# A change to a kernel

A Trainium2 kernel in raw Bass. Each change is traced through the code before it is run; then its result is given, and at the end why.

## The inputs

From the reference program:

~~~python
D_MODEL = 1024
BATCH = 1
SEQ = 512
DEPTH = 2
N_MEM = 256
EPS = 1e-6
D_MIX = D_MODEL
MLA_HEADS = 8
MLA_NOPE = 64
MLA_ROPE = 32
MLA_V = 64
Q_LORA = 256
KV_LORA = 128
ROPE_THETA = 10000.0
Q_BLOCK = 128
MLA_WIDTH = MLA_HEADS * MLA_V
SG_HEADS = 8
SG_WIDTH = D_MIX - MLA_WIDTH
SG_HEAD_DIM = SG_WIDTH // SG_HEADS
CHUNK = 128
MEM_HEADS = 4
MEM_HEAD_DIM = D_MODEL // MEM_HEADS
D_FF = 2816
CONV_W = 3
IN_COLS = Q_LORA + KV_LORA + MLA_ROPE + 2 * SG_WIDTH
kernel_name = "hybrid_mla_gmlp_memory_convffn_encoder"
_drawn_inputs = setup_inputs
def setup_inputs(seed: int = 0) -> dict:
    key = jax.random.key(seed)
    ks = jax.random.split(key, 32)
    def nrm(k, shape, scale):
        return jax.random.normal(k, shape, jnp.float32) * scale
    def gain(k, shape):
        return 1.0 + 0.02 * jax.random.normal(k, shape, jnp.float32)
    L = DEPTH
    x = nrm(ks[0], (BATCH, SEQ, D_MODEL), 1.0)
    mem = nrm(ks[1], (BATCH, N_MEM, D_MODEL), 1.0)
    positions = (jnp.arange(SEQ, dtype=jnp.int32)[None, :]
                 + jax.random.randint(ks[2], (BATCH, 1), 0, 4096, dtype=jnp.int32))
    return {
        "x": x,
        "mem": mem,
        "positions": positions,
        "norm_mix_g": gain(ks[3], (L, D_MODEL)),
        "w_in": nrm(ks[4], (L, D_MODEL, IN_COLS), D_MODEL ** -0.5),
        "q_norm_g": gain(ks[5], (L, Q_LORA)),
        "w_uq": nrm(ks[6], (L, Q_LORA, MLA_HEADS * (MLA_NOPE + MLA_ROPE)), Q_LORA ** -0.5),
        "kv_norm_g": gain(ks[7], (L, KV_LORA)),
        "w_ukv": nrm(ks[8], (L, KV_LORA, MLA_HEADS * (MLA_NOPE + MLA_V)), KV_LORA ** -0.5),
        "sg_ln_g": gain(ks[9], (L, SG_WIDTH)),
        "sg_ln_b": nrm(ks[10], (L, SG_WIDTH), 0.02),
        "sg_w_s": nrm(ks[11], (L, SG_HEADS, CHUNK, CHUNK), 0.5 * CHUNK ** -0.5),
        "sg_b_s": gain(ks[12], (L, SG_HEADS, CHUNK)),
        "out_norm_mla_g": gain(ks[13], (L, MLA_WIDTH)),
        "out_norm_sg_g": gain(ks[14], (L, SG_WIDTH)),
        "w_out": nrm(ks[15], (L, D_MIX, D_MODEL), D_MIX ** -0.5),
        "norm_mem_g": gain(ks[16], (L, D_MODEL)),
        "mem_norm_g": gain(ks[17], (L, D_MODEL)),
        "w_mq": nrm(ks[18], (L, D_MODEL, D_MODEL), D_MODEL ** -0.5),
        "w_mkv": nrm(ks[19], (L, D_MODEL, 2 * D_MODEL), D_MODEL ** -0.5),
        "w_mo": nrm(ks[20], (L, D_MODEL, D_MODEL), D_MODEL ** -0.5),
        "norm_ffn_g": gain(ks[21], (L, D_MODEL)),
        "w_up": nrm(ks[22], (L, D_MODEL, 2 * D_FF), D_MODEL ** -0.5),
        "conv_w": nrm(ks[23], (L, CONV_W, 2 * D_FF), CONV_W ** -0.5),
        "conv_b": nrm(ks[24], (L, 2 * D_FF), 0.02),
        "w_down": nrm(ks[25], (L, D_FF, D_MODEL), D_FF ** -0.5),
        "final_norm_g": gain(ks[26], (D_MODEL,)),
    }
def setup_inputs(seed=0):
    import zlib
    import numpy as np
    out = dict(_drawn_inputs(seed))
    spreads = {}
    factors = {'q_norm_g': 5.062,
     'sg_ln_g': 8.0,
     'sg_ln_b': 8.0,
     'sg_b_s': 4.974,
     'out_norm_mla_g': 3.748,
     'out_norm_sg_g': 3.893,
     'norm_mem_g': 8.0,
     'mem_norm_g': 8.0,
     'norm_ffn_g': 3.752,
     'conv_b': 3.656,
     'final_norm_g': 2.814}
    for name, (base, spread) in spreads.items():
        noise = np.random.default_rng([zlib.crc32(name.encode()), seed]).standard_normal(out[name].shape)
        drawn = base * np.exp(spread * noise) if base else spread * noise
        out[name] = __import__('jax').numpy.asarray(drawn.astype(out[name].dtype))
    for name, factor in factors.items():
        out[name] = (out[name] * factor).astype(out[name].dtype)
    return out
~~~

## The kernel

This version passes the check below. Parts that the changes do not touch are left out, as marked.

~~~python
import numpy as np
from contextlib import ExitStack
import concourse.bass as bass
from concourse import mybir
F32 = mybir.dt.float32
F32R = mybir.dt.float32r
I32 = mybir.dt.int32
ALU = mybir.AluOpType
ACT = mybir.ActivationFunctionType
AXX = mybir.AxisListType.X
P = 128
DEPTH, SEQ, D, N_MEM = 2, 512, 1024, 256
KD = D // P
TT = SEQ // P
EPS = 1e-6
HEADS, NOPE, ROPE, VD = 8, 64, 32, 64
QK = NOPE + ROPE
Q_LORA, KV_LORA = 256, 128
SG, SG_HEADS, SG_HD = 512, 8, 64
MEM_HEADS, MEM_HD = 4, 256
MT = N_MEM // P
D_FF = 2816
FT = D_FF // P
SCALE = float(QK) ** -0.5
MEM_SCALE = float(MEM_HD) ** -0.5
BLK = 1024
RAW, SPLIT = 4, 4
AHEAD = 3
B_LAT = 0
B_U = B_LAT + 4
B_WV = B_U + 4
B_V = B_WV + 2
B_HEAD = (B_WV + 1, B_V + 4, B_V + 5, B_V + 7)
B_WS = B_V + 6
B_OUT = B_V + 8
B_MK = B_OUT + 8
B_MV = B_MK + 8
B_MQ = B_MV + 8
B_MO = B_MQ + 8
B_UP = (B_MO + 8, B_MO + 8 + 24 + 12)
B_DN = (B_UP[0] + 24, B_UP[1] + 20)
GROUPS = (6, 5)
EARLY = 2
WARM = 16
BLOCKS = B_DN[1] + 10
assert BLOCKS % SPLIT == 0 and BLOCKS % RAW == 0
MIX, NQ, NKV, MLA, MTOK, MEM, FFN = range(7)
NORM_TILES = (8, 2, 1, 4, 8, 8, 8)
NORM_DIM = (D, Q_LORA, KV_LORA, HEADS * VD, D, D, D)
NORM_COLS = (SEQ, SEQ, SEQ, SEQ, N_MEM, SEQ, SEQ)
# ... lines 51 to 80 left out
        self.sem = ctx.enter_context(nc.semaphore(name))
# ... lines 82 to 84 left out
def encoder_program(nc, blocks_d, xT_d, memT_d, pos_d, par_d, ln_d, fin_d, freq_d, out_d):
    with ExitStack() as ctx:
        def sb(name, shape, dt=F32):
            return ctx.enter_context(nc.sbuf_tensor(name, shape, dt))
        def sig(name, per_layer, start=0):
            return Signal(ctx, nc, name, per_layer, start)
        x = sb("x", [P, KD, SEQ])
        h_hi = sb("h_hi", [P, KD, SEQ], F32R)
        h_lo = sb("h_lo", [P, KD, SEQ], F32R)
        raw = sb("raw", [P, RAW, BLK])
        w_hi = sb("w_hi", [P, SPLIT, BLK], F32R)
        w_lo = sb("w_lo", [P, SPLIT, BLK], F32R)
# ... lines 97 to 102 stand in the diff
        ones = sb("ones", [P, P])
        ident = sb("ident", [P, P])
        pairs = sb("pairs", [P, P])
        small = sb("small", [P, 96])
        q_hi, q_lo, k_hi, k_lo = (arena[:, 2 * i:2 * i + 2, :] for i in range(4))
        v_hi, v_lo = arena[:, 8:12, :], arena[:, 12:16, :]
        pt_hi = (arena[:, 16:20, :], h_hi[:, 0:4, :])
        pt_lo = (arena[:, 20:24, :], h_lo[:, 0:4, :])
        sv_hi, sv_lo = h_hi[:, 4:8, :], h_lo[:, 4:8, :]
        cq_hi, cq_lo = arena[:, 24:26, :], arena[:, 26:28, :]
        ckv_hi, ckv_lo = arena[:, 28:29, :], arena[:, 29:30, :]
# ... lines 114 to 145 left out
        ps = [ctx.enter_context(nc.psum_tensor(f"ps{i}", [P, SEQ], F32)) for i in range(8)]
# ... lines 147 to 153 left out
        used = sig("used", BLOCKS, SPLIT)
# ... lines 155 to 182 left out
        kpe_ready = sig("kpe_ready", 1)
        kpe_hi = sig("kpe_hi", 2)
        u_done = sig("u_done", 4)
        vg_done = sig("vg_done", 4)
        vn_done = sig("vn_done", 4)
        gated_root = sig("gated_root", 1)
        svh_done = sig("svh_done", 4)
        svl_done = sig("svl_done", 4)
        v_mm = sig("v_mm", TT - 1)
        mq_mm = sig("mq_mm", 6)
        wv_mm = sig("wv_mm", TT - 1)
# ... lines 194 to 205 stand in the diff
        exp_done = sig("exp_done", HEADS * TT)
        turned = sig("turned", HEADS * TT)
        pth_done = sig("pth_done", HEADS * TT)
        ptl_done = sig("ptl_done", HEADS * TT)
        pv_mm = sig("pv_mm", HEADS)
        rsum_done = sig("rsum_done", HEADS)
        hrec_done = sig("hrec_done", HEADS)
        spread = sig("spread", HEADS)
        o_done = sig("o_done", HEADS)
        mix_mm = sig("mix_mm", SG_HEADS // 2 - 1)
        gated = sig("gated", SG_HEADS)
# ... lines 217 to 235 left out
        oml_done = sig("oml_done", 8)
        tap1 = sig("tap1", 2 * FT)
        taps = sig("taps", 4 * FT)
        scaled = sig("scaled", 2 * FT, 8)
        silu_done = sig("silu_done", FT)
        prod_done = sig("prod_done", FT)
        fh_done = sig("fh_done", FT)
        fl_done = sig("fl_done", FT)
        dve_passed = ctx.enter_context(nc.semaphore("dve_passed"))
        pe_passed = ctx.enter_context(nc.semaphore("pe_passed"))
        N_STEP = 73
# ... lines 247 to 254 stand in the diff
        @block.sync
        def _(sp):
            sp.dma_start(mix_g[:, 0:KD], par_d[0, :, G_MIX:G_MIX + KD]).then_inc(gain_in[0], 16)
            for n in range(RAW):
                sp.dma_start(x[:, 2 * n:2 * n + 2, :], xT_d[:, 2 * n:2 * n + 2, :]).then_inc(x_in[n], 16)
                sp.dma_start(raw[:, n, :], blocks_d[n]).then_inc(raw_in[n].sem, 16)
            with sp.Fori(0, DEPTH * BLOCKS // RAW - 1) as i:
                for r in range(RAW):
                    sp.wait_ge(lo_done.sem, i * RAW + (r + 1))
                    sp.dma_start(raw[:, r, :],
                                 blocks_d[bass.ds(i * RAW + (r + RAW), 1), :, :].rearrange("a p n -> (a p) n"))\
# ... lines 266 to 271 left out
        def _(gp):
            gp.memset(ones[:, :], 1.0).then_inc(const_done, 1)
            gp.memset(ident[:, :], 0.0).then_inc(const_done, 1)
            gp.wait_ge(const_done, 2)
            gp.affine_select(out=ident[:, :], in_=ident[:, :], compare_op=ALU.not_equal, fill=1.0, base=0,
                             pattern=[[-1, P]], channel_multiplier=1).then_inc(const_done, 1)
            gp.memset(pairs[:, :], 0.0).then_inc(const_done, 1)
            gp.memset(turn_q[0:64, 0, :], 1.0).then_inc(const_done, 1)
            gp.wait_ge(const_done, 5)
            for r in (64, 96):
                for c in (64, 96):
                    gp.tensor_copy(pairs[r:r + 32, c:c + 32], ident[r:r + 32, r:r + 32]).then_inc(const_done, 1)
            def layer(l):
                def need(s, n):
                    gp.wait_ge(s.sem, s.at(l, n))
                def low(b, i=0, step=0):
                    gp.wait_ge(hi_done.sem, l * BLOCKS + i * step + (b + 1))
                    gp.tensor_tensor(w_lo[:, b % SPLIT, :], raw[:, b % RAW, :], w_hi[:, b % SPLIT, :].bitcast(F32),
                                     ALU.subtract).then_inc(lo_done.sem, 1)
                def lows(b0, n):
                    with gp.Fori(0, n // SPLIT) as i:
                        for r in range(SPLIT):
                            low(b0 + r, i, SPLIT)
                    for r in range(n // SPLIT * SPLIT, n):
                        low(b0 + r)
                def query_low(h):
# ... lines 298 to 303 stand in the diff
                        .then_inc(svl_done.sem, 1)
# ... lines 305 to 310 stand in the diff
                    if h % 2 == 1:
# ... lines 312 to 317 stand in the diff
                def mprobs(i):
                    need(mrecip_done, i + 1)
                    gp.tensor_tensor(em[:, i % 4, :], em[:, i % 4, :],
                                     rin[:, i % 4:i % 4 + 1].to_broadcast([P, N_MEM]), ALU.mult)\
                        .then_inc(mprob_done.sem, 1)
                for i in range(MEM_HEADS * TT):
                    mprobs(i)
                lows(B_MO + AHEAD, BLOCKS - (B_MO + AHEAD))
            for l in range(DEPTH):
                layer(l)
        @block.scalar
        def _(act):
            act.sem_inc(used.sem, SPLIT)
            act.dma_start(work[64:128, 2, :].bitcast(I32), pos_d.to_broadcast([2 * ROPE, SEQ])).then_inc(const_in, 16)
# ... lines 332 to 335 left out
            def hi(l, m, t, x_tiles, later=0):
# ... lines 337 to 339 left out
                act.activation(h_hi[:, t, :], x[:, t, :], ACT.Copy, scale=g).then_inc(nhi_done.sem, 1)
# ... lines 341 to 351 left out
            def layer(l):
                def need(s, n):
                    act.wait_ge(s.sem, s.at(l, n))
                def split(b, i=0, step=0):
# ... lines 356 to 358 left out
                    act.wait_ge(used.sem,
                                l * BLOCKS + i * step + (b + 1))
                    act.activation(w_hi[:, b % SPLIT, :], raw[:, r, :], ACT.Copy).then_inc(hi_done.sem, 1)
# ... lines 362 to 364 left out
                def block_used(b):
                    need(used, b + 1)
# ... lines 367 to 382 left out
                def his(m, dst, blocks={}):
                    n = NORM_COLS[m]
                    for t in range(NORM_TILES[m]):
# ... lines 386 to 388 left out
                        act.activation(dst(t), sq[:, t % 2, 0:n], ACT.Copy,
# ... lines 390 to 421 left out
                block_used(B_LAT + 3)
                for j in range(2):
                    act.activation(cq_hi[:, j, :], ps[4 + j][:, :], ACT.Copy, scale=par[:, G_Q + j:G_Q + j + 1])\
# ... lines 425 to 429 left out
                for p in range(2):
                    act.activation(k_hi[64:128, p, :], ps[7][64:128, :], ACT.Copy).then_inc(kpe_hi.sem, 1)
# ... lines 432 to 434 left out
                his(NKV, lambda t: ckv_hi[:, t, :])
# ... lines 436 to 440 left out
                ahead(B_WV)
                for t in range(TT):
                    if t < TT - 1:
                        need(wv_mm, t + 1)
                    else:
                        block_used(B_WV)
                    act.activation(v_hi[:, t, :], ps[BB[t]][:, :], ACT.Copy).then_inc(vh_done.sem, 1)
                for t in range(TT):
                    act.activation(u[:, t, :], ps[BA[t]][:, :], ACT.Gelu_apprx_tanh, scale=rs_tok[:, t:t + 1])\
                        .then_inc(u_done.sem, 1)
                ahead(B_HEAD[0])
# ... lines 452 to 463 stand in the diff
                        need(turned, i - 3)
                    act.activation(e[i % 4], ps[BS[i % 3]][:, :], ACT.Exp, bias=low_score[:, i % 4:i % 4 + 1],
                                   scale=-1.0, accum_out=hsum[:, i % 8:i % 8 + 1]).then_inc(exp_done.sem, 1)
                def turned_hi(i):
                    need(turned, i + 1)
                    h, t = divmod(i, TT)
                    if t == 0 and h >= 2:
                        need(pv_mm, h - 1)
                    act.activation(pt_hi[h % 2][:, :, P * t:P * t + P],
                                   ps[i % 2][:, :].rearrange("p (k q) -> p k q", k=TT), ACT.Copy)\
                        .then_inc(pth_done.sem, 1)
                def copy_sums(h):
# ... lines 476 to 478 left out
                    act.activation(rsum, ps[sum_bank(h)][0:64, :], ACT.Copy).then_inc(rsum_done.sem, 1)
                def square_output(t):
                    need(o_done, 2 * t + 2)
                    if t == 0:
                        need(svl_done, 4)
                    if t == 3:
                        need(add_done, ADD0[MLA] + 1)
                    act.activation(acc_o if t == 0 else sq_o[:, (t - 1) % 2, :], o_mla[:, t, :], ACT.Square)\
                        .then_inc(sq_done.sem, 1)
                def gate_turned(f):
# ... lines 489 to 497 stand in the diff
                    exps(i)
                for b in range(B_V + 1, B_V + 4):
                    ahead(b)
                for t in range(TT):
                    if t < TT - 1:
                        need(v_mm, t + 1)
                    else:
                        block_used(B_V + 3)
                    act.activation(vt[:, t, :], ps[BA[t]][:, :], ACT.Gelu_apprx_tanh, scale=rs_tok[:, t:t + 1])\
                        .then_inc(vg_done.sem, 1)
                act.preload_act_table_set("natural_log_exp_and_others")
                for i in range(HEADS * TT):
                    h, t = divmod(i, TT)
                    if i + 3 < HEADS * TT:
                        exps(i + 3)
                    turned_hi(i)
                    if t == 0 and h == 0:
                        ahead(B_HEAD[1])
                    if t == 0 and h + 2 < HEADS:
                        q_part(h + 2)
                    if (h, t) in SQUARE_STEPS:
                        square_output(SQUARE_STEPS.index((h, t)))
# ... lines 520 to 526 stand in the diff
                        ahead(B_OUT)
                    if (h, t) == ROOT_STEP:
                        small_root(1)
                    if (h, t) == GATED_ROOT:
                        small_root(2)
                    for c in SCALED_STEPS.get((h, t), ()):
                        need(gated_root, 1)
                        act.activation(u[:, c, :], u[:, c, :], ACT.Copy, scale=sm_t[:, c:c + 1])\
                            .then_inc(sg_normed.sem, 1)
                    if h == HEADS - 1:
                        gate_turned(t)
                    if (h, t) in SPLIT_STEPS:
                        g = SPLIT_STEPS.index((h, t))
                        need(vn_done, g + 1)
                        act.activation(sv_hi[:, g, :], vt[:, g, :], ACT.Copy).then_inc(svh_done.sem, 1)
# ... lines 542 to 553 left out
                def keys(g):
                    block_used(B_MK + 4 * g + 3)
                    for j in range(4):
                        act.activation(km_hi[:, 4 * g + j, :], ps[(BB, BA)[g][j]][:, 0:N_MEM], ACT.Copy)\
                            .then_inc(kmh_done.sem, 1)
                def values(g):
                    block_used(B_MV + 4 * g + 3)
                    for j in range(MT):
                        act.activation(vm_hi[:, 2 * j + g, :], ps[4 + 2 * g + j][:, :], ACT.Copy)\
                            .then_inc(vmh_done.sem, 1)
                def queries(g):
                    for j in range(4):
                        if j < 3:
                            need(mq_mm, 3 * g + j + 1)
                        else:
                            block_used(B_MQ + 4 * g + 3)
                        act.activation(qm_hi[:, 4 * g + j, :], ps[(BA, BB)[g][j]][:, :], ACT.Copy)\
# ... lines 571 to 596 left out
                def mturned_hi(i):
# ... lines 598 to 601 left out
                    act.activation(pm_hi[h % 2][:, :, P * t:P * t + P],
                                   ps[4 + i % 2][:, 0:MT * P].rearrange("p (k q) -> p k q", k=MT), ACT.Copy)\
                        .then_inc(pmh_done.sem, 1)
                def outputs(h):
                    for j in range(2):
                        need(mpv_mm, 2 * h + j + 1)
                        act.activation(qm_hi[:, 2 * h + j, :], ps[6 + j][:, :], ACT.Copy)\
# ... lines 609 to 632 left out
                def up_group(half, r, i, step):
# ... lines 634 to 651 left out
                    for j in range(2):
# ... lines 653 to 655 left out
                        act.activation(dst, conv[:, bank + 2 * j:bank + 2 * j + 1, :], ACT.Copy).then_inc(fh_done.sem, 1)
# ... lines 657 to 684 left out
        def _(dve):
# ... lines 686 to 698 left out
            def angles():
# ... lines 700 to 704 left out
                prep(dve.tensor_scalar(kt, kt, ROUND, None, ALU.subtract))
# ... lines 706 to 714 left out
            def low_and_add(l, m, t, later=0):
# ... lines 716 to 718 left out
                dve.scalar_tensor_tensor(out=h_lo[:, t, :], in0=x[:, t, :], scalar=g, in1=h_hi[:, t, :].bitcast(F32),
                                         op0=ALU.mult, op1=ALU.subtract).then_inc(nlo_done.sem, 1)
# ... lines 721 to 733 left out
            def layer_tools(l):
                count = [0]
                def need(s, n):
                    dve.wait_ge(s.sem, s.at(l, n))
# ... lines 738 to 753 left out
                def apply(m, src, hi, lo):
# ... lines 755 to 760 left out
                    for t in range(NORM_TILES[m]):
# ... lines 762 to 764 left out
                        dve.scalar_tensor_tensor(out=lo(t), in0=sq[:, t % 2, 0:n],
                                                 scalar=par[:, GAIN[m] + t:GAIN[m] + t + 1], in1=hi(t).bitcast(F32),
                                                 op0=ALU.mult, op1=ALU.subtract).then_inc(nlo_done.sem, 1)
# ... lines 768 to 773 left out
            def layer(l):
# ... lines 775 to 793 left out
                need(used, B_LAT + 4)
                dve.tensor_tensor(lat_kv, ps[6][:, :], rs, ALU.mult).then_inc(lat_done.sem, 1)
                dve.tensor_tensor(key, ps[7][64:128, :], rs[64:128, :], ALU.mult).then_inc(lat_done.sem, 1)
                for j in range(2):
                    need(nhi_done, TILE0[NQ] + j + 1)
                    need(sq_done, TILE0[NQ] + j + 1)
                    dve.scalar_tensor_tensor(out=cq_lo[:, j, :], in0=ps[4 + j][:, :], scalar=par[:, G_Q + j:G_Q + j + 1],
                                             in1=cq_hi[:, j, :].bitcast(F32), op0=ALU.mult, op1=ALU.subtract)\
# ... lines 802 to 814 left out
                for p in range(2):
                    link(dve.tensor_tensor(k_lo[64:128, p, :], ps[7][64:128, :], k_hi[64:128, p, :].bitcast(F32),
                                           ALU.subtract))
                newton(NKV, nv_kv)
                apply(NKV, lambda t: lat_kv, lambda t: ckv_hi[:, t, :], lambda t: ckv_lo[:, t, :])
                need(r0_done, WIDE[NQ] + 1)
                link(dve.tensor_tensor(rs, acc, acc, ALU.mult))
                link(dve.scalar_tensor_tensor(out=rs, in0=rs, scalar=0.5, in1=nv, op0=ALU.mult, op1=ALU.mult))
                link(dve.scalar_tensor_tensor(out=rs, in0=rs, scalar=-1.5, in1=acc, op0=ALU.add, op1=ALU.mult))
                link(dve.tensor_tensor(turn_q[:, 1, :], turn_q[:, 0, :], rs, ALU.mult))
                for t in range(TT):
                    need(vh_done, t + 1)
                    dve.tensor_tensor(v_lo[:, t, :],
                                      ps[BB[t]][:, :], v_hi[:, t, :].bitcast(F32), ALU.subtract)\
                        .then_inc(vl_done.sem, 1)
                def q_part(h):
                    need(qp_mm, h + 1)
                    if h >= 2:
# ... lines 833 to 841 stand in the diff
                    need(mm, i + 1)
                    link(dve.reduce_max(mx[:, c], scores, AXX))
                    dve.tensor_scalar(nmx[:, c], mx[:, c], minus_scale[:, i % TT:i % TT + 1], None, ALU.mult)\
                        .then_inc(done.sem, 1)
                def recip(i):
                    c = slice(i % 4, i % 4 + 1)
                    need(mexp_done, i + 1)
                    dve.reciprocal(rin[:, c], sums[:, c]).then_inc(mrecip_done.sem, 1)
                def amax(i):
                    need(score_mm, i + 1)
                    dve.tensor_reduce(low_score[:, i % 4:i % 4 + 1], ps[BS[i % 3]][:, :], AXX, ALU.min)\
                        .then_inc(nmax_done.sem, 1)
                def recip_sums(h):
                    need(exp_done, TT * h + TT)
                    c = slice(4 * (h % 2), 4 * (h % 2) + 4)
# ... lines 857 to 867 left out
                def turned_lo(i):
                    need(pth_done, i + 1)
                    h, t = divmod(i, TT)
                    c = slice(P * t, P * t + P)
                    dve.tensor_tensor(pt_lo[h % 2][:, :, c], ps[i % 2][:, :].rearrange("p (k q) -> p k q", k=TT),
                                      pt_hi[h % 2][:, :, c].bitcast(F32), ALU.subtract).then_inc(ptl_done.sem, 1)
# ... lines 874 to 877 left out
                def gated_heads(n):
                    for s in range(2 * n, 2 * n + 2):
                        if n < SG_HEADS // 2 - 1:
                            need(mix_mm, n + 1)
                        else:
                            need(used, B_WS + 1)
                        us = u[:, :, SG_HD * s:SG_HD * s + SG_HD]
                        dve.scalar_tensor_tensor(out=us, in0=ps[2][:, (s % 2) * 256:(s % 2) * 256 + 256]
                                                 .rearrange("p (c d) -> p c d", c=TT),
                                                 scalar=par[:, C_BS + s:C_BS + s + 1], in1=us,
                                                 op0=ALU.add, op1=ALU.mult).then_inc(gated.sem, 1)
                def gate_turned(f):
                    need(sgh_done, f + 1)
# ... lines 891 to 899 stand in the diff
                    h, t = divmod(i, TT)
                    if i + 4 < HEADS * TT:
# ... lines 902 to 909 stand in the diff
                    if t == 2:
                        recip_sums(h)
                    if (h, t) in ADD_STEPS:
                        add_square(ADD_STEPS.index((h, t)) + 1)
                    if (h, t) in STAT_STEPS:
                        c = STAT_STEPS.index((h, t))
                        need(vg_done, c + 1)
                        statistics(vt, c)
                        if c == TT - 1:
                            dve.tensor_scalar(sm_v, mv[:, :, 1], EPS, None, ALU.add).then_inc(s_v.sem, 1)
                    if (h, t) == NORM_STEPS[0]:
                        small_root(1)
                        need(ln_in, 16)
                    if (h, t) in NORM_STEPS:
                        g = NORM_STEPS.index((h, t))
                        link(dve.scalar_tensor_tensor(out=vt[:, g, :], in0=vt[:, g, :], scalar=mv[:, g, 0:1],
                                                      in1=ln_gb[:, 0, :], op0=ALU.subtract, op1=ALU.mult))
# ... lines 927 to 950 left out
                need(used, B_OUT + 4)
                def residual(b_last, banks, t0, tile_mm=None):
                    for j in range(4):
                        if tile_mm and j < 3:
                            need(tile_mm, j + 1)
                        elif tile_mm or j == 0:
                            need(used, b_last + 1)
# ... lines 958 to 964 left out
                def values_lo(g):
                    for j in range(MT):
                        need(vmh_done, MT * g + j + 1)
                        dve.tensor_tensor(vm_lo[:, 2 * j + g, :], ps[4 + 2 * g + j][:, :],
                                          vm_hi[:, 2 * j + g, :].bitcast(F32), ALU.subtract).then_inc(vml_done.sem, 1)
                for g in range(2):
                    for t in range(4 * g, 4 * g + 4):
                        low_and_add(l, MEM, t)
                    for j in range(4):
                        need(kmh_done, 4 * g + j + 1)
                        dve.tensor_tensor(km_lo[:, 4 * g + j, :], ps[(BB, BA)[g][j]][:, 0:N_MEM],
                                          km_hi[:, 4 * g + j, :].bitcast(F32), ALU.subtract).then_inc(kml_done.sem, 1)
# ... lines 977 to 983 left out
                def queries_lo(g):
                    for j in range(4):
                        need(qmh_done, 4 * g + j + 1)
                        dve.tensor_tensor(qm_lo[:, 4 * g + j, :], ps[(BA, BB)[g][j]][:, :],
                                          qm_hi[:, 4 * g + j, :].bitcast(F32), ALU.subtract).then_inc(qml_done.sem, 1)
# ... lines 989 to 991 left out
                def mturned_lo(i):
                    need(pmh_done, i + 1)
                    h, t = divmod(i, TT)
                    c = slice(P * t, P * t + P)
                    dve.tensor_tensor(pm_lo[h % 2][:, :, c], ps[4 + i % 2][:, 0:MT * P].rearrange("p (k q) -> p k q", k=MT),
                                      pm_hi[h % 2][:, :, c].bitcast(F32), ALU.subtract).then_inc(pml_done.sem, 1)
                def outputs(h):
                    for j in range(2):
                        need(omh_done, 2 * h + j + 1)
                        dve.tensor_tensor(qm_lo[:, 2 * h + j, :], ps[6 + j][:, :],
                                          qm_hi[:, 2 * h + j, :].bitcast(F32), ALU.subtract).then_inc(oml_done.sem, 1)
# ... lines 1003 to 1023 left out
                def up_group(half, r, i, step):
# ... lines 1025 to 1031 left out
                    def outer(j, s):
# ... lines 1033 to 1036 left out
                        dve.scalar_tensor_tensor(out=c[:, 1:SEQ], in0=a[:, 0:SEQ - 1], scalar=col(C_W0 + at),
                                                 in1=c[:, 1:SEQ], op0=ALU.mult, op1=ALU.add).then_inc(taps.sem, 1)
                        dve.wait_ge(taps.sem, l * (4 * FT) + i * (8 * step) + (2 * n + 1 + taps.start))
                        dve.scalar_tensor_tensor(out=c[:, 0:SEQ - 1], in0=a[:, 1:SEQ], scalar=col(C_W2 + at),
                                                 in1=c[:, 0:SEQ - 1], op0=ALU.mult, op1=ALU.add).then_inc(taps.sem, 1)
# ... lines 1042 to 1047 left out
                    def low(j):
                        dve.wait_ge(fh_done.sem, l * FT + i * (2 * step) + (2 * g + j + 1))
                        at = bass.ds(i * (2 * step) + (2 * r + j), 1) if step else slice(2 * r + j, 2 * r + j + 1)
                        dve.tensor_tensor(hid_lo[:, at, :], conv[:, bank + 2 * j:bank + 2 * j + 1, :],
                                          hid_hi[:, at, :].bitcast(F32), ALU.subtract).then_inc(fl_done.sem, 1)
                    dve.wait_ge(used.sem, l * BLOCKS + i * (4 * step) + (B_UP[half] + 4 * r + 4 + SPLIT))
# ... lines 1054 to 1086 left out
            for j in range(4):
# ... lines 1088 to 1090 left out
                else:
                    dve.wait_ge(used.sem, used.at(DEPTH - 1, BLOCKS))
# ... lines 1093 to 1102 left out
        def _(pe):
# ... lines 1104 to 1106 left out
            def layer(l):
                def need(s, n):
                    pe.wait_ge(s.sem, s.at(l, n))
                def block_ready(b, i=0, step=0):
                    pe.wait_ge(lo_done.sem, l * BLOCKS + i * step + (b + 1))
                def product3(out, a_hi, a_lo, b_hi, b_lo, first, last):
                    pe.matmul(out, a_hi, b_hi, start=first, stop=False)
                    pe.matmul(out, a_hi, b_lo, start=False, stop=False)
                    return pe.matmul(out, a_lo, b_hi, start=False, stop=last)
# ... lines 1116 to 1135 left out
                def project(b0, banks, x_hi, x_lo, ready, n=SEQ, cols=None, blocks=4, i=0, step=0,
# ... lines 1137 to 1139 left out
                    for n_kp, kp in enumerate(order):
                        block_ready(b0 + n_kp, i, step)
                        wh, wl = halves(b0 + n_kp, 512)
# ... lines 1143 to 1145 left out
                        for jk, j in turns(len(banks), final):
# ... lines 1147 to 1151 left out
                            c = cols[j] if cols else slice(P * j, P * j + P)
                            last = product3(ps[banks[j]][0:c.stop - c.start, 0:n], wh[:, jk, c], wl[:, jk, c],
# ... lines 1154 to 1157 left out
                        last.then_inc(used.sem, 1)
                def project_tokens(b0, banks, x_hi, x_lo, ready, between=None, at=2, tile_mm=None):
                    for kp in range(4):
# ... lines 1161 to 1163 left out
                        wh, wl = halves(b0 + kp, 512)
                        for jk, j in turns(len(banks), kp == 3):
# ... lines 1166 to 1168 left out
                            c = slice(P * j, P * j + P)
                            last = product3(ps[banks[j]][:, :], x_hi[:, k, c], x_lo[:, k, c],
                                            wh[:, jk, :], wl[:, jk, :], k == 0, k == 7)
                            if tile_mm and k == 7 and j < len(banks) - 1:
                                last.then_inc(tile_mm.sem, 1)
                        last.then_inc(used.sem, 1)
# ... lines 1175 to 1187 left out
                project(B_LAT, BB, h_hi, h_lo, normed(MIX),
                        cols=[slice(0, 128), slice(128, 256), slice(256, 384), slice(320, 448)],
# ... lines 1190 to 1192 left out
                block_ready(B_WV)
                wh, wl = halves(B_WV, 512)
                need(nlo_done, TILE0[NKV] + 1)
                for t in range(TT):
                    c = slice(P * t, P * t + P)
                    last = product3(ps[BB[t]][:, :], ckv_hi[:, 0, c], ckv_lo[:, 0, c], wh[:, 0, :], wl[:, 0, :],
                                    True, True)
                    if t < TT - 1:
                        last.then_inc(wv_mm.sem, 1)
                last.then_inc(used.sem, 1)
                def q_proj(h):
                    b = B_HEAD[h // 2]
                    if h % 2 == 0:
# ... lines 1206 to 1212 stand in the diff
                        c = slice((2 * k + h % 2) * P, (2 * k + h % 2) * P + P)
# ... lines 1214 to 1236 stand in the diff
                    product3(ps[BS[i % 3]][:, :], q_hi[:, h % 2, c], q_lo[:, h % 2, c],
                             k_hi[:, h % 2, :], k_lo[:, h % 2, :], True, True).then_inc(score_mm.sem, 1)
                def turn(i):
                    need(exp_done, i + 1)
                    need(*((ptl_done, i - 1) if i >= 2 else (vg_done, 4)))
                    for k in range(TT):
                        last = pe.transpose(ps[i % 2][:, P * k:P * k + P], e[i % 4][:, P * k:P * k + P], ident[:, :])
                    last.then_inc(turned.sem, 1)
                def attend(h, ks=range(TT)):
                    if ks[0] == 0:
                        need(ptl_done, TT * h + TT)
                        if h > 0:
                            need(o_done, h)
                    c = slice(VD * h, VD * h + VD)
                    for k in ks:
                        last = product3(ps[B_PV][0:VD, :], v_hi[:, k, c], v_lo[:, k, c],
# ... lines 1253 to 1255 left out
                def spread_sums(h):
# ... lines 1257 to 1259 left out
                    elif h > 0:
# ... lines 1261 to 1268 left out
                def mix(n):
                    if n == 0:
                        block_ready(B_WS)
                        need(svl_done, 4)
                    else:
                        need(gated, 2 * n)
                    need(rsum_done, MIX_STEPS[n][0])
                    wh, wl = halves(B_WS, P)
                    for s in range(2 * n, 2 * n + 2):
                        c = slice(SG_HD * s, SG_HD * s + SG_HD)
                        out = ps[2][:, (s % 2) * 256:(s % 2) * 256 + 256].rearrange("p (c d) -> p c d", c=TT)
                        last = product3(out, wh[:, s, :], wl[:, s, :], sv_hi[:, :, c], sv_lo[:, :, c], True, True)
                    last.then_inc((mix_mm if n < SG_HEADS // 2 - 1 else used).sem, 1)
# ... lines 1282 to 1288 stand in the diff
                        need(sgl_done, f - 1)
                    for t in range(TT):
                        last = pe.transpose(ps[BT[f % 2]][:, P * t:P * t + P], u[:, t, P * f:P * f + P], ident[:, :])
                    last.then_inc(sg_turned.sem, 1)
                def output_mixed(k, js=range(4)):
                    b = B_OUT + (k // 2 + 2) % 4
                    if js[0] == 0 and k % 2 == 0:
                        block_ready(b)
                    if js[0] == 0:
                        need(*((sgl_done, k - 3) if k >= 4 else (nlo_done, TILE0[MLA] + k + 1)))
                    wh, wl = halves(b, 512)
                    for j in js:
                        if k == 4:
                            need(*((exp_done, HEADS * TT) if j < 2 else (sgl_done, j + 1)))
                        c = slice(P * j, P * j + P)
                        last = product3(ps[BO[j]][:, :], wh[:, k % 2, c], wl[:, k % 2, c], h_hi[:, k, :], h_lo[:, k, :],
# ... lines 1305 to 1313 stand in the diff
                need(u_done, 4)
                project_tokens(B_V, BA, h_hi, h_lo, lambda k: None, between=first_scores, tile_mm=v_mm)
                scores(3)
                for i in range(HEADS * TT):
                    h, t = divmod(i, TT)
                    if i + 4 < HEADS * TT:
                        scores(i + 4)
                    turn(i)
                    if t == 0 and h >= 1:
                        spread_sums(h - 1)
                    if i == 0:
# ... lines 1325 to 1332 stand in the diff
                        mix(MIX_STEPS.index((h, t)))
                    if h == HEADS - 1:
                        turn_gated(t)
                output_mixed(4, range(0, 2))
                spread_sums(HEADS - 1)
                attend(HEADS - 1)
                output_mixed(4, range(2, 4))
                output_mixed(5)
                sum_squares(MLA, 0, acc_t=acc_o)
                for k in (6, 7, 0, 1, 2, 3):
                    output_mixed(k)
# ... lines 1344 to 1359 left out
                def mscores(i):
# ... lines 1361 to 1363 left out
                    elif t == 0:
# ... lines 1365 to 1367 left out
                    c = slice(P * t, P * t + P)
                    for k in range(2):
                        f = 2 * h + k
                        last = product3(ps[BM[i % 4]][:, 0:N_MEM], qm_hi[:, f, c], qm_lo[:, f, c],
# ... lines 1372 to 1379 left out
                def mattend(h):
                    need(pml_done, TT * h + TT)
                    need(*((oml_done, 2 * h) if h >= 1 else (qml_done, 8)))
                    for j in range(2):
                        f = 2 * h + j
                        c = slice((f % 4) * P, (f % 4) * P + P)
                        for k in range(MT):
                            at = 2 * k + f // 4
                            last = product3(ps[6 + j][:, :], vm_hi[:, at, c], vm_lo[:, at, c],
# ... lines 1389 to 1394 left out
                def output_part(k):
# ... lines 1396 to 1399 left out
                    wh, wl = halves(b, 512)
                    for j in range(4):
                        if k == 0:
                            need(mexp_done, 13 + j)
                        c = slice(P * j, P * j + P)
                        last = product3(ps[BA[j]][:, :], wh[:, k % 2, c], wl[:, k % 2, c], qm_hi[:, k, :],
                                        qm_lo[:, k, :], k == 0, k == KD - 1)
                    if k % 2 == 1:
                        last.then_inc(used.sem, 1)
# ... lines 1409 to 1460 left out
def _weight_blocks(w_in, w_uq, w_ukv, w_s, w_out, w_mkv, w_mq, w_mo, w_up, w_down):
# ... lines 1462 to 1470 left out
    out[B_V:B_V + 4] = _pack(w_in, c3 + SG, SG)
    ukv = w_ukv.reshape(KV_LORA, HEADS, NOPE + VD)
    out[B_WV, :, 0:HEADS * VD] = ukv[:, :, NOPE:].reshape(KV_LORA, HEADS * VD)
    uq = w_uq.reshape(2, P, HEADS, QK)
    half = ROPE // 2
    for p in range(HEADS // 2):
        for k in range(2):
            for i in range(2):
                c = (2 * k + i) * P
                out[B_HEAD[p], :, c:c + QK] = uq[k, :, 2 * p + i]
                out[B_HEAD[p], :, c + QK:c + QK + half] = uq[k, :, 2 * p + i, NOPE + half:]
                out[B_HEAD[p], :, c + QK + half:c + P] = uq[k, :, 2 * p + i, NOPE:NOPE + half]
        out[B_HEAD[p], :, 4 * P:4 * P + 2 * NOPE] = ukv[:, 2 * p:2 * p + 2, 0:NOPE].reshape(P, 2 * NOPE)
    out[B_WS] = w_s.transpose(2, 0, 1).reshape(P, SG_HEADS * P)
# ... lines 1485 to 1502 left out
def kernel(**inputs):
# ... lines 1504 to 1521 left out
    arrays = {
        "blocks": blocks,
        "xT": np.ascontiguousarray(a["x"][0].T.reshape(KD, P, SEQ).transpose(1, 0, 2)),
# ... lines 1525 to 1534 left out
    out = nc.dram_tensor("outT_d", (P, KD, SEQ), F32, kind="ExternalOutput").ap()
# ... lines 1536 to 1538 left out
    return np.ascontiguousarray(outT.transpose(1, 0, 2).reshape(D, SEQ).T)[None]
~~~

## The check

Each version is built for the chip and then run in the instruction-level simulator with its race detector on. The run must end, and the outputs must be finite and agree with the reference within bounds. A version can fail by a data race, a semaphore race, a deadlock, NaN or inf, wrong values, a read of memory that it has not written, or a refusal by the build. The simulator fills memory that was never written with NaN and refuses most reads of bytes that still belong to an earlier tile.

## Change 1, to the kernel above

~~~diff
--- before.py
+++ after.py
@@ -97,6 +97,7 @@
         arena = sb("arena", [P, 32, SEQ], F32R)
         work = sb("work", [P, 19, SEQ])
         turn_q = sb("turn_q", [P, 2, SEQ])
+        k_odd = sb("k_odd", [64, SEQ])
         par = sb("par", [P, NPAR])
         mix_g = sb("mix_g", [P, (DEPTH + 1) * KD])
         freq = sb("freq", [P, 4])
@@ -194,12 +195,13 @@
         vh_done = sig("vh_done", 4)
         vl_done = sig("vl_done", 4)
         qp_mm = sig("qp_mm", HEADS)
-        kp_mm = sig("kp_mm", HEADS // 2)
+        kst_done = sig("kst_done", HEADS // 2)
         qh_done = sig("qh_done", HEADS)
         qf_done = sig("qf_done", HEADS)
         ql_done = sig("ql_done", HEADS)
         kh_done = sig("kh_done", HEADS)
-        kl_done = sig("kl_done", HEADS)
+        kl_done = sig("kl_done", HEADS // 2)
+        kodd_done = sig("kodd_done", HEADS // 2)
         mrecip_done = sig("mrecip_done", MEM_HEADS * TT)
         score_mm = sig("score_mm", HEADS * TT)
         nmax_done = sig("nmax_done", HEADS * TT)
@@ -247,8 +249,8 @@
         dve_step = sig("dve_step", N_STEP)
         def q_bank(h):
             return (4, 6)[h] if h < 2 else 4
-        def k_bank(h):
-            return (5, 7)[h] if h < 2 else 4
+        def k_bank(p):
+            return 5 if p == 0 else 4
         def sum_bank(h):
             return 2 if h < HEADS - 1 else 1
         block = ctx.enter_context(nc.Block())
@@ -298,6 +300,10 @@
                     need(qh_done, h + 1)
                     gp.tensor_tensor(q_lo[:, h % 2, :], qf[:, h % 2, :], q_hi[:, h % 2, :].bitcast(F32),
                                      ALU.subtract).then_inc(ql_done.sem, 1)
+                def key_low(p):
+                    need(kh_done, 2 * p + 2)
+                    gp.tensor_tensor(k_lo[0:64, 1, :], k_odd[:, :], k_hi[0:64, 1, :].bitcast(F32), ALU.subtract)\
+                        .then_inc(kodd_done.sem, 1)
                 def gate_low(t):
                     need(svh_done, t + 1)
                     gp.tensor_tensor(sv_lo[:, t, :], vt[:, t, :], sv_hi[:, t, :].bitcast(F32), ALU.subtract)\
@@ -305,6 +311,7 @@
                 lows(0, B_V + AHEAD)
                 for h in range(2):
                     query_low(h)
+                key_low(0)
                 for b in range(B_V + AHEAD, B_V + 7):
                     low(b)
                 for h in range(HEADS):
@@ -312,6 +319,8 @@
                         low(B_V + 7 + h // 2)
                     if h + 2 < HEADS:
                         query_low(h + 2)
+                        if h % 2 == 1:
+                            key_low((h + 2) // 2)
                     for g in {1: (0,), 2: (1, 2, 3)}.get(h, ()):
                         gate_low(g)
                 lows(B_OUT + 3, B_MO + AHEAD - (B_OUT + 3))
@@ -452,12 +461,15 @@
                 def q_part(h):
                     need(qf_done, h + 1)
                     act.activation(q_hi[:, h % 2, :], qf[:, h % 2, :], ACT.Copy).then_inc(qh_done.sem, 1)
-                def k_part(h):
-                    if h % 2 == 0:
-                        need(kp_mm, h // 2 + 1)
-                    else:
-                        block_used(B_HEAD[h // 2])
-                    act.activation(k_hi[0:64, h % 2, :], ps[k_bank(h)][0:64, :], ACT.Copy).then_inc(kh_done.sem, 1)
+                def k_even(p):
+                    block_used(B_HEAD[p])
+                    act.activation(k_hi[0:64, 0, :], ps[k_bank(p)][0:64, :], ACT.Copy).then_inc(kh_done.sem, 1)
+                    if p > 0:
+                        need(kodd_done, p)
+                    act.activation(k_odd[:, :], ps[k_bank(p)][64:128, :], ACT.Copy).then_inc(kst_done.sem, 1)
+                def k_second(p):
+                    need(kst_done, p + 1)
+                    act.activation(k_hi[0:64, 1, :], k_odd[:, :], ACT.Copy).then_inc(kh_done.sem, 1)
                 def exps(i):
                     need(nmax_done, i + 1)
                     if i >= 4:
@@ -489,9 +501,10 @@
                     need(sg_turned, f + 1)
                     act.activation(h_hi[:, 4 + f, :], ps[BT[f % 2]][:, :], ACT.Copy,
                                    scale=par[:, G_SG + f:G_SG + f + 1]).then_inc(sgh_done.sem, 1)
-                for h in range(2):
-                    q_part(h)
-                    k_part(h)
+                q_part(0)
+                k_even(0)
+                q_part(1)
+                k_second(0)
                 ahead(B_V)
                 act.preload_act_table_set("natural_log_exp_and_others")
                 for i in range(3):
@@ -520,7 +533,10 @@
                     if t == 1 and h >= 1:
                         copy_sums(h - 1)
                     if t == 1 and h + 2 < HEADS:
-                        k_part(h + 2)
+                        if h % 2 == 0:
+                            k_even((h + 2) // 2)
+                        else:
+                            k_second((h + 2) // 2)
                     if t == 2 and h in (2, 4, 6):
                         ahead(B_V + 4 + h // 2)
                     if (h, t) == (7, 0):
@@ -833,9 +849,9 @@
                         need(ql_done, h - 1)
                     dve.tensor_tensor(qf[:, h % 2, :], ps[q_bank(h)][:, :], turn_q[:, 1, :], ALU.mult)\
                         .then_inc(qf_done.sem, 1)
-                def k_part(h):
-                    need(kh_done, h + 1)
-                    dve.tensor_tensor(k_lo[0:64, h % 2, :], ps[k_bank(h)][0:64, :], k_hi[0:64, h % 2, :].bitcast(F32),
+                def k_even(p):
+                    need(kh_done, 2 * p + 1)
+                    dve.tensor_tensor(k_lo[0:64, 0, :], ps[k_bank(p)][0:64, :], k_hi[0:64, 0, :].bitcast(F32),
                                       ALU.subtract).then_inc(kl_done.sem, 1)
                 def maximum(i, mm, done, scores, minus_scale):
                     c = slice(i % 4, i % 4 + 1)
@@ -891,9 +907,9 @@
                     dve.scalar_tensor_tensor(out=h_lo[:, 4 + f, :], in0=ps[BT[f % 2]][:, :],
                                              scalar=par[:, G_SG + f:G_SG + f + 1], in1=h_hi[:, 4 + f, :].bitcast(F32),
                                              op0=ALU.mult, op1=ALU.subtract).then_inc(sgl_done.sem, 1)
-                for h in range(2):
-                    q_part(h)
-                    k_part(h)
+                q_part(0)
+                k_even(0)
+                q_part(1)
                 for i in range(4):
                     amax(i)
                 for i in range(HEADS * TT):
@@ -902,8 +918,8 @@
                         amax(i + 4)
                     if t == 0 and h + 2 < HEADS:
                         q_part(h + 2)
-                    if t == 2 and h + 2 < HEADS:
-                        k_part(h + 2)
+                    if t == 2 and h % 2 == 0 and h + 2 < HEADS:
+                        k_even((h + 2) // 2)
                     if t == 3 and h >= 1:
                         attended(h - 1)
                     turned_lo(i)
@@ -1206,7 +1222,9 @@
                         block_ready(b)
                     wh, wl = halves(b, BLK)
                     if h >= 2:
-                        need(kl_done, h)
+                        need(kl_done, h // 2 + h % 2)
+                        need(kst_done, h // 2 + h % 2)
+                        need(qf_done, h)
                     else:
                         need(vl_done, 2 * h + 1)
                     for k in range(2):
@@ -1214,23 +1232,23 @@
                         last = product3(ps[q_bank(h)][:, :], wh[:, 0, c], wl[:, 0, c], cq_hi[:, k, :], cq_lo[:, k, :],
                                         k == 0, k == 1)
                     last.then_inc(qp_mm.sem, 1)
-                def k_proj(h):
-                    b = B_HEAD[h // 2]
+                def k_proj(p):
+                    b = B_HEAD[p]
                     wh, wl = halves(b, BLK)
-                    c = slice(4 * P + (h % 2) * NOPE, 4 * P + (h % 2) * NOPE + NOPE)
-                    if h >= 2:
-                        need(qf_done, h + 1)
+                    c = slice(4 * P, 4 * P + 2 * NOPE)
+                    if p > 0:
+                        need(qf_done, 2 * p + 1)
                     else:
-                        need(vl_done, 2 * h + 2)
-                    product3(ps[k_bank(h)][0:NOPE, :], wh[:, 0, c], wl[:, 0, c], ckv_hi[:, 0, :], ckv_lo[:, 0, :],
-                             True, True).then_inc((used if h % 2 else kp_mm).sem, 1)
+                        need(vl_done, 2)
+                    product3(ps[k_bank(p)][:, :], wh[:, 0, c], wl[:, 0, c], ckv_hi[:, 0, :], ckv_lo[:, 0, :],
+                             True, True).then_inc(used.sem, 1)
                 def scores(i):
                     h, t = divmod(i, TT)
                     if t == 0:
-                        need(kl_done, h + 1)
+                        need(*((kodd_done, h // 2 + 1) if h % 2 else (kl_done, h // 2 + 1)))
                         need(ql_done, h + 1)
                     if i == 0:
-                        need(kl_done, 2)
+                        need(qf_done, 2)
                     if i >= 3:
                         need(exp_done, i - 2)
                     c = slice(P * t, P * t + P)
@@ -1282,7 +1300,7 @@
                 def turn_gated(f):
                     if f == 0:
                         need(sg_normed, 4)
-                        need(kl_done, HEADS)
+                        need(qf_done, HEADS)
                     elif f == 1:
                         need(exp_done, HEADS * TT - 2)
                     else:
@@ -1305,9 +1323,9 @@
                                         k == 4, k == 3)
                     if k % 2 == 1 and js[-1] == 3:
                         last.then_inc(used.sem, 1)
-                for h in range(2):
-                    q_proj(h)
-                    k_proj(h)
+                q_proj(0)
+                q_proj(1)
+                k_proj(0)
                 def first_scores():
                     for i in range(3):
                         scores(i)
@@ -1325,8 +1343,8 @@
                         q_proj(2)
                     if t in (1, 2) and h >= 1:
                         attend(h - 1, range(2 * t - 2, 2 * t))
-                    if t == 1 and h + 2 < HEADS:
-                        k_proj(h + 2)
+                    if t == 1 and h % 2 == 0 and h + 2 < HEADS:
+                        k_proj((h + 2) // 2)
                     if t == 3 and h + 3 < HEADS:
                         q_proj(h + 3)
                     if (h, t) in MIX_STEPS:
~~~

### Trace

1. The hunks, in order.
 - SBUF gains `k_odd` [64, 512] F32, 2 KiB per partition.
 - Signals: `kp_mm` goes. `kst_done`(4) and `kodd_done`(4) arrive, and `kl_done` shrinks from 8 to 4.
 - `k_bank(p)`: bank 5 for p = 0, otherwise bank 4. Bank 7 is no longer a key bank.
 - GpSimd: `key_low(p)` writes `k_lo[0:64, 1]`, called after `query_low(1)` and at h = 1, 3, 5.
 - Scalar: `k_even(p)` writes `k_hi[0:64, 0]` and `k_odd`; `k_second(p)` writes `k_hi[0:64, 1]`. New prologue order, and new loop calls at t = 1.
 - Vector: `k_even(p)` writes `k_lo[0:64, 0]`, in the prologue and at t = 2 of even h.
 - PE: new waits in `q_proj`, one `k_proj(p)` per pair with 128 output rows, new waits in `scores` and `turn_gated`, new order and call sites.

2. Operands of the merged product. `out[B_HEAD[p], :, 4 * P:4 * P + 2 * NOPE]` holds the NOPE columns of heads 2p and 2p+1, 64 each, so c = 512..639 gives even keys on rows 0..63 and odd keys on rows 64..127. The output is 512 fp32 in one bank. ACT reads `ps[k_bank(p)][64:128, :]` and writes `k_odd`. GpSimd reads only SBUF in `key_low`, with all three operands starting at partition 0. These uses fit the engines' access rules.

3. Values of the odd head. `k_odd` is F32, `k_hi[0:64, 1]` its F32R copy, and `k_odd - k_hi` the low part. `k_second` waits `kst_done` p+1. `key_low` waits `kh_done` 2p+2. The increments of `kh_done` come from ACT alone in the order k_even(0), k_second(0), k_even(1), k_second(1), so 2p+1 marks the even copy and 2p+2 the odd one. `scores` at odd h waits `kodd_done` h//2+1, and at even h `kl_done` h//2+1. The data arrive before use.

4. Overwriting `k_hi`, `k_lo` and `k_odd`. `k_even(1)` runs at ACT (0,1), after `exps(4)`, which needs score 4 finished; head 0's scores 0..3 are therefore done. `k_second(1)` runs at (1,1), after `exps(8)`; head 1's scores 4..7 are done. `k_odd` is rewritten only after `need(kodd_done, p)`. These close.

5. Bank 4 in the loop. On PE the order is q_proj(2), k_proj(1) at (0,1), q_proj(3) at (0,3), q_proj(4) at (1,3), k_proj(2) at (2,1). k_proj(1) waits `qf_done` 3, so the DVE read of q_proj(2) is over. q_proj(3) waits `kl_done` 2 and `kst_done` 2, covering both the DVE read of rows 0..63 and the ACT read of rows 64..127. q_proj(4) waits `qf_done` 4. The reuse of bank 4 is guarded on both readers.

6. Can ACT's odd read collide with DVE's even read? DVE starts after the even copy's `kh_done`, while ACT may be reading rows 64..127. The Trainium skill's page on PSUM states that different 32-partition quadrants of one bank may be accessed at the same time and measured it clean. Rows 0..63 and 64..127 share no quadrant.

7. `used` now fires for B_HEAD[1] in k_proj(1) at (0,1), before q_proj(3) reads the same block at (0,3). Can the slot be refilled too early? The block is B_V+4, and its slot's next owner is B_V+8. The ACT call that prepares that one appears to be `ahead(B_V + 4 + h // 2)` at (2,2), reading `ahead(b)` as the split of b+AHEAD. By then ACT has passed `q_part(3)` at (1,0), whose `qf_done` needs q_proj(3). The early release is harmless there; for p = 2 the refill at (4,2) follows `q_part(5)` at (3,0).

8. Bank 5 in the prologue. Which banks do the first scores write? Latents sit in `ps[4 + j]`, `ps[6]` and `ps[7]`, written through `BB`, so BB is banks 4..7. `project_tokens(B_V, BA, ...)` is accumulating when `first_scores` runs between its blocks, so the three banks of `BS` cannot be in BA. The values in BB are read while BA still holds u, so BA is banks 0..3. Bank 4 carries q_proj(2) and later heads while scores run. That leaves BS as banks 5, 6, 7 in some order, and scores 0, 1, 2 write all three.

9. Who still reads bank 5 then? `k_proj(0)` writes it. ACT runs `k_even(0)`: first the copy of rows 0..63 (`kh_done` = 1), then `act.activation(k_odd[:, :], ps[k_bank(p)][64:128, :], ACT.Copy)` (`kst_done` = 1). DVE runs `k_even(0)` after `kh_done` 1 (`kl_done` = 1), then `q_part(1)` (`qf_done` = 2).

10. What does `scores(0)` wait for? `kl_done` 1, `ql_done` 1 and `qf_done` 2; scores 1 and 2 add nothing, since t is not 0 and i < 3.
 - `kl_done` 1 follows `kh_done` 1, the ACT instruction before the odd copy.
 - `ql_done` 1 follows `qh_done` 1, earlier still.
 - `qf_done` 2 follows `qp_mm` 2 and DVE's own order; DVE never waits on `kst_done`.
 None of the three carries the completion of the copy to `k_odd`.

11. Does anything else order it? The `kst_done` waits on PE are in `q_proj` under `if h >= 2`, reached first by q_proj(2), inside the loop. `scores(4)` waits `kodd_done` 1, also in the loop. For the V blocks, GpSimd runs `lows(0, B_V + AHEAD)`, blocks through B_V+2, before `query_low(0)`; the matching ACT splits precede `q_part(0)`. Only B_V+3 comes from `ahead(B_V)`, after `k_second(0)`, and with `at=2` the scores come before that block; the call line itself is left out. `need(u_done, 4)` is older than the copy. So the matmul of scores 0, 1 or 2 into bank 5 rows 64..127 and ACT's read of those rows have no semaphore path between them. Scores write all 128 query rows, so the bytes overlap.

12. Was this covered before? The old `need(kl_done, 2)` followed DVE's reads of both key banks, each of which followed ACT's read of the same rows. The replacement `need(qf_done, 2)` covers bank 6, and `kl_done` 1 covers bank 5's lower half only. The upper half has a reader on ACT alone and no wait.

13. Remaining place: `k_even(3)` at ACT (4,1) calls `block_used(B_V + 7)`, a count that includes B_WS, released by `mix(3)`. Before, the same count was required only at (5,1). If MIX_STEPS puts `mix(3)` in head 5, ACT would stall at (4,1) while PE cannot get past head 4. MIX_STEPS is left out, so this is open.

14. Weighing. The bank 5 write-after-read is present in the first layer on the printed lines, before the loop; the cycle over `mix(3)` would come later and depends on an unseen list. The simulated copy would probably finish early, so values need not be hurt, but the detector judges ordering. The forecast is a data race on bank 5 between ACT's `k_odd` copy and the first scores.

Verdict before the run: it fails with a data race (chance of passing: 14 in 100).

### Result

The version failed with a data race.

~~~text
PsumBankConflict: PSUM bank conflict (core 0): PE WRITE(ps5) and the earlier Activation READ(ps5) both use PSUM bank 5, partitions 64-95, and nothing orders them: the earlier instruction is Activation instruction #63 and engine PE is only synchronized with Activation instructions through #62.
Prior Instruction I-594 : ACT Activation out=[dt.float32@k_odd_set:[[512, 64], [1, 512]]] in=[dt.float32@ps5_set+32768:[[512, 64], [1, 512]], 0, 1, 0] func=ActivationFunctionType.Copy  update:S[kst_done]++1
Current Instruction I-6562 :  PE Matmult out=[dt.float32@ps5_set:[[512, 128], [1, 512]]] in=[dt.float32r@arena_set+2048:[[16384, 128], [1, 512]], dt.float32r@arena_set+256:[[16384, 128], [1, 128]]] start_tensor_calc=True stop_tensor_calc=False tile_size=(128, 128) tile_position=(0, 0) 
~~~

## Trying a fix

Steps 10 to 12 found it. Activation #63, updating `kst_done`, is the `k_odd` copy; PE knows Activation only through #62. The matmul's stationary offset 256 is t = 2, its moving offset 2048 is `k_hi` slot 0: score 2. PE needs `kst_done` 1 before the first scores.

~~~diff
--- before.py
+++ after.py
@@ -1249,4 +1249,5 @@
                         need(ql_done, h + 1)
                     if i == 0:
+                        need(kst_done, 1)
                         need(qf_done, 2)
                     if i >= 3:
~~~

`kst_done` 1 marks the end of the upper-half read, so every first score follows it. The copy waits only for `k_proj(0)`, which PE issues earlier, so the wait closes no cycle. Later uses of bank 4 already wait on `kst_done`. The remaining risk is step 13: `k_even(3)` counts the release by `mix(3)`, whose place is unseen; a deadlock there would have been hidden by this race. Chance of passing: 66 in 100.

The patched version deadlocked.

~~~text
DeadlockException: Deadlock detected!
simulate(): machine quiescent with 17 timeline(s) still parked — deadlock:
  core 0 I-13330: parked on SemWait { wait: SyncWait { sync_type: semaphore, id: 105, ant_name: Some("lo_done"), wait_mode: sem_ge_reg, wait_value: None, wait_reg: Some("SP_tmp_71") }, receive_overhead_ns: 0 }
  core 0 I-208: parked on SemWait { wait: SyncWait { sync_type: semaphore, id: 104, ant_name: Some("hi_done"), wait_mode: sem_ge_imm, wait_value: Some(20), wait_reg: None }, receive_overhead_ns: 35 }
  core 0 I-210: parked on DeviceAcquire { device: Engine { engine: Pool, component: WAIT_STAGE }, role: OTHER, parts: DeviceParts { mask: 65535, mode: 0 } }
  core 0 I-212: parked on DeviceAcquire { device: Engine { engine: Pool, component: WAIT_STAGE }, role: OTHER, parts: DeviceParts { mask: 65535, mode: 0 } }
[cut]
~~~

### A second try, on top of the first

The first fault is gone; the deadlock it hid now shows, likely step 13's. The message is cut. Its `hi_done` 20 is `low(B_V + 9)` at GpSimd h = 5 (`B_V` is 10), so Scalar likely stands at (4,1): `k_even(3)` counts `used` through `B_V + 7`, including `mix(3)`. With 21 exponentials issued, PE stops at `scores(24)`, which needs 22. `mix(3)` lies beyond it, or waits for Vector work that does. Releasing `B_HEAD[3]` at (4,1) is also wrong for `gated_heads(3)`: `k_proj(3)` would supply the count of `B_WS`. A repair needs a separate signal for the keys and the block release back at its old place, step 1 of odd heads. The first transpose of `turn` there has no increment yet.

~~~diff
--- before.py
+++ after.py
@@ -196,4 +196,5 @@
         vl_done = sig("vl_done", 4)
         qp_mm = sig("qp_mm", HEADS)
+        kp_mm = sig("kp_mm", HEADS // 2 - 1)
         kst_done = sig("kst_done", HEADS // 2)
         qh_done = sig("qh_done", HEADS)
@@ -463,5 +464,8 @@
                     act.activation(q_hi[:, h % 2, :], qf[:, h % 2, :], ACT.Copy).then_inc(qh_done.sem, 1)
                 def k_even(p):
-                    block_used(B_HEAD[p])
+                    if p == 0:
+                        block_used(B_HEAD[p])
+                    else:
+                        need(kp_mm, p)
                     act.activation(k_hi[0:64, 0, :], ps[k_bank(p)][0:64, :], ACT.Copy).then_inc(kh_done.sem, 1)
                     if p > 0:
@@ -1242,5 +1246,5 @@
                         need(vl_done, 2)
                     product3(ps[k_bank(p)][:, :], wh[:, 0, c], wl[:, 0, c], ckv_hi[:, 0, :], ckv_lo[:, 0, :],
-                             True, True).then_inc(used.sem, 1)
+                             True, True).then_inc((kp_mm if p else used).sem, 1)
                 def scores(i):
                     h, t = divmod(i, TT)
@@ -1261,4 +1265,6 @@
                     for k in range(TT):
                         last = pe.transpose(ps[i % 2][:, P * k:P * k + P], e[i % 4][:, P * k:P * k + P], ident[:, :])
+                        if k == 0 and i in (5, 13, 21):
+                            last.then_inc(used.sem, 1)
                     last.then_inc(turned.sem, 1)
                 def attend(h, ks=range(TT)):
~~~

`k_even(3)` then waits only for `k_proj(3)`, as the old even-head copy did at the same step. Turns 5, 13 and 21 are (1,1), (3,1) and (5,1), after the last `q_proj` on each block, so `used` still rises once per block, in the old order. The risks are `mix(3)` falling after turn 21, which the passing version makes unlikely, and one more semaphore. A hidden third fault is possible. Chance of passing: 83 in 100.

The patched version passed the check.

The run confirms that the wait and the regrouped releases together satisfy the check; the patched version was not run on a chip. They cure both faults and keep the merged product. The wait at `i == 0` also holds scores 0 and 1, where score 2 alone needs it. The place of `mix(3)` was guessed from left-out lines, and the stop at `k_even(3)` was inferred from one wait of a cut message; the pass after that wait was moved off `used` bears it out. PE does not get as far as `scores(24)`: `q_proj(7)` at (4,3) comes before it and needs `kl_done` 4, which follows the stalled first copy of `k_even(3)`. `k_even(3)` does not wait "only" for `k_proj(3)`: its second copy has `need(kodd_done, p)`.

## Why change 1 failed

The first rule comes from the message, and the Trainium skill's page on PSUM says two engines on one bank and quadrant at once raise an error. In the kernel before the change the odd key of the first pair had its own bank, and `need(kl_done, 2)` followed both heads' ACT and DVE reads. Whether a chip would meet it is timing: ACT may well be finished before score 2, so harm is possible but not settled (not run).

The second rule: `used` is one running count, so a wait for block b is met by any b + 1 releases of the layer, and covers block b only if b is among the first b + 1 of them; releases in index order ensure that. `k_even(3)` in head 4 waited for `B_HEAD[3]`, a count that includes the release of `B_WS`, one index lower, before PE could make that release. Before the change the release and the wait for it stood in head 5, at (5,1), and the even key had `kp_mm` of its own.

The trace in hindsight. Step 11 decided the race, with step 10. The message settles step 8's inference of bank 5 and narrows step 11's "scores 0, 1 or 2" to score 2.

Step 13 left a doubt open, and the second run, which deadlocked, bears it out: step 14 was right that a cycle over `mix(3)` would come later. Step 7 tested the early release for p = 1 and p = 2 and not for p = 3, where the count of `B_WS` is at stake.

Steps 7, 8, 11 and 13 lean on left-out lines (`ahead`, `BS`, the call of `between`, MIX_STEPS). The patched version gives the later keys a signal apart from `used`, so it passes without showing where `mix(3)` stands.

To carry over. When one PSUM bank's result is split between two readers, check that each reader's completion, not just the first copy's signal, reaches the next writer of the quadrants it read. When a release that feeds a running count, or a wait on that count, is moved, check that the releases still come in the order the waits assume, and that no release the wait counts depends on work behind that wait.
